# A change to a kernel

A Trainium2 kernel in raw Bass. Each change is traced through the code before it is run; then its result is given, and at the end why.

## The inputs

From the reference program:

~~~python
D_MODEL = 1024
BATCH = 1
SEQ = 512
DEPTH = 1
CTX_LEN = 256
GRID_W = 64
D_MIX = D_MODEL
D_CONV = D_MIX // 2
D_RWKV = D_MIX - D_CONV
RWKV_HEAD = 64
RWKV_HEADS = D_RWKV // RWKV_HEAD
W_LORA = 64
A_LORA = 64
G_LORA = 128
N_DIR = 2
D_FF = ((8 * D_MODEL // 3 + 127) // 128) * 128
PROJ = 3 * D_CONV + 3 * D_RWKV + W_LORA + A_LORA + G_LORA
RMS_EPS = 1e-6
GN_EPS = 64e-5
DECAY_SCALE = math.exp(-0.5)
MIX_WIDTH = D_MODEL
HG_HEADS = 4
HG_DK = 128
HG_DV = 128
HG_KEY_WIDTH = HG_HEADS * HG_DK
HG_VAL_WIDTH = HG_HEADS * HG_DV
HG_CHUNK = 64
ATT_HEADS = 8
ATT_KV_HEADS = 2
ATT_GROUP = ATT_HEADS // ATT_KV_HEADS
ATT_HD = 64
ATT_Q_WIDTH = ATT_HEADS * ATT_HD
ATT_KV_WIDTH = ATT_KV_HEADS * ATT_HD
WINDOW = 128
ATT_BLOCK = 128
HG_COLS = 2 * HG_KEY_WIDTH + 2 * HG_VAL_WIDTH
ATT_COLS = ATT_Q_WIDTH + 2 * ATT_KV_WIDTH
IN_COLS = HG_COLS + ATT_COLS
D_FF_2 = 2816
CONV_W = 3
EPS = 1e-6
_drawn_inputs = setup_inputs
def setup_inputs(seed=0):
    out = dict(first_inputs(seed))
    for name, value in second_inputs(seed + 1).items():
        if name != "x":
            out[name + "_2"] = value
    return out
def setup_inputs(seed=0):
    import zlib
    import numpy as np
    out = dict(_drawn_inputs(seed))
    spreads = {}
    factors = {'ctx': 3.706,
     'c_ctx': 8.0,
     'rw_w_up': 3.573,
     'rw_k_k': 8.0,
     'rw_k_a': 5.677,
     'rw_ln_g': 3.886,
     'rw_ln_b': 8.0,
     'ffn_conv_b': 8.0,
     'b_attn_2': 3.978,
     'hg_norm_w_2': 5.973,
     'sinks_2': 8.0,
     'norm_ffn_w_2': 3.902,
     'conv_b_2': 5.795,
     'final_norm_w_2': 2.865}
    for name, (base, spread) in spreads.items():
        noise = np.random.default_rng([zlib.crc32(name.encode()), seed]).standard_normal(out[name].shape)
        drawn = base * np.exp(spread * noise) if base else spread * noise
        out[name] = __import__('jax').numpy.asarray(drawn.astype(out[name].dtype))
    for name, factor in factors.items():
        out[name] = (out[name] * factor).astype(out[name].dtype)
    return out
~~~

## The kernel

This version passes the check below. Parts that the changes do not touch are left out, as marked.

~~~python
from contextlib import ExitStack
import numpy as np
import concourse.bass as bass
from concourse import mybir
F32 = mybir.dt.float32
F32R = mybir.dt.float32r
U32 = mybir.dt.uint32
ALU = mybir.AluOpType
ACT = mybir.ActivationFunctionType
AX = mybir.AxisListType
P = 128
D = 1024
KB = D // P
TX = 512
TC = 256
# ... lines 16 to 19 left out
GRID_W = 64
GRID_H = TX // GRID_W
# ... lines 22 to 24 left out
HD = 64
L = 64
NJ = 4
NCC, NCX = TC // L, TX // L
NC = NCC + NCX
LEVELS = 6
HC = 128
NH = 4
NB = TX // HC
# ... lines 34 to 56 left out
def constants():
# ... lines 58 to 61 left out
    def both(a):
# ... lines 63 to 79 left out
        before, upto = (t < s, t <= s) if d == 0 else (t > s, t >= s)
# ... lines 81 to 100 left out
STAGES = (("ADA1", 8, 1), ("W_IN", 8, 2), ("W_INB", 1, 3), ("W_INC", 4, 4), ("ADA2", 16, 1), ("W_OUT", 4, 2),
# ... lines 102 to 106 left out
    for _ in range(_slots):
# ... lines 108 to 118 left out
PIECE, FREED = {}, []
_n = 0
for _name, _slots, _per in STAGES:
    PIECE[_name] = _n
    for _ in range(_slots):
# ... lines 124 to 128 left out
def in_pairs(eng, n, body, peel=False):
    first = 0
    if peel:
        body(0, 0)
        body(0, 1)
        first = 1
# ... lines 135 to 139 left out
def two_blocks(nc, xT, ctxT, vec, con, band, w8, w11, lora, gup, outT):
    with ExitStack() as ctx:
# ... lines 142 to 144 left out
        def sem(*names):
            for name in names:
                s[name] = ctx.enter_context(nc.semaphore(name))
        banks = [ctx.enter_context(nc.psum_tensor(f"bank{b}", [P, 512], F32)) for b in range(8)]
# ... lines 149 to 157 left out
        rstd_c = sb("rstd_c", [P, TC])
        NARENA = 41792
# ... lines 160 to 176 left out
        def low_high(name, at, at_high, n, t):
            lo = overlay(f"{name}_lo", at, F32R, n, t)
# ... lines 179 to 187 left out
        ycv = low_high("ycv", at_px, at_n, 4, TX)
        yrw = low_high("yrw", at_s + 6 * 4 * TX, at_px + 4 * TX, 4, TX)
        w_out = pieces("w_out", 0, at_kk)
# ... lines 191 to 203 left out
            def take(self, *shape):
                n = int(np.prod(shape))
                a = self.of[:, self.at:self.at + n]
                self.at += n
                assert self.at <= NARENA, self.at
                names = " ".join(f"d{i}" for i in range(len(shape)))
                return a.rearrange(f"p ({names}) -> p {names}",
                                   **{f"d{i}": n for i, n in enumerate(shape)}) if len(shape) > 1 else a
        def vcol(name, *shape):
            o, w = VEC[name]
            a = v[:, o:o + w]
            if not shape:
                return a
            names = " ".join(f"d{i}" for i in range(len(shape)))
            return a.rearrange(f"p ({names}) -> p {names}", **{f"d{i}": n for i, n in enumerate(shape)})
# ... lines 219 to 225 left out
        def spread(a, *shape):
            return a.unsqueeze(len(a.shape)).broadcast_to([P, *shape])
        ident, ones, headones = kcol("ident"), kcol("ones"), kcol("headones")
# ... lines 229 to 242 left out
        y_conv, rT, g_lo = px[:, 0:4], px[:, 12:16], px[:, 16]
        y_sum, bonus = px[:, 4:8], px[:, 8:12]
# ... lines 245 to 259 left out
        gup_sb = Area(NARENA - 4 * P).take(4 * P)
# ... lines 261 to 266 left out
        class Scan:
# ... lines 268 to 272 left out
            def rest(self, d):
# ... lines 274 to 278 left out
                self.X, self.Y = (AS.take(NJ, L) for _ in range(2))
# ... lines 280 to 285 left out
        for d, sc in enumerate(scans):
            sc.rest(d)
        state_pad = [gates[:, d, 1, 0:2] for d in range(2)]
        unka = AS.take(NJ)
# ... lines 290 to 297 stand in the diff
        pad1 = [a.rearrange("p y x -> p (y x)")[:, 0:TX + 2] for a in pad]
        conv = [A4.take(TX) for _ in range(2)]
        silu = [A4.take(TX) for _ in range(2)]
        tap_w = [A4.take(10) for _ in range(2)]
        h_2 = Area(at_h).take(KB, TX)
        A5 = Area(0)
        qh, kh, vv, g2, aq = (A5.take(4, TX) for _ in range(5))
# ... lines 305 to 307 left out
        Z = [A5.take(NHB * HC) for _ in range(2)]
# ... lines 309 to 319 left out
        small = [[A6.take(4) for _ in range(5)] for _ in range(4)]
# ... lines 321 to 330 left out
            return slice(0 if i else HC, 2 * HC)
        sem("x_in", "ctx_in", "vec_in", "con_in", "con_in2", "lora_in", "ada_in0", "ada_in1", "ada_in2", "slot_in0", "slot_in1")
        sem("product", "taken")
        sem("silu_c", "ada_row", "ada_turned", "mod", "squares", "square_sum", "mean_sq", "root", "root_mm", "sq_acc", "normed")
# ... lines 335 to 341 stand in the diff
            sem(*(f"{n}{d}" for n in per_scan))
        sem("unka", "pad_S")
        sem("pads_clean", "gate_in", "first_tap", "conv", "silu", "val_free")
        sem("masks_in", "lb", "forget", "cum_f", "cum_scan", "keys_hg", "g_silu", "pads2")
        sem("h_d", "h_e", "h_z", "h_mm", "h_s", "h_t", "h_ec", "h_qe", "h_v_mm", "h_v", "h_k_mm", "h_k", "h_ds", "h_S",
            "h_o_mm", "h_o", "h_r_mm", "h_n")
        sem("a_s_mm", "a_ds", "a_p", "a_es", "a_pn", "a_v_mm", "a_v", "a_t_mm", "a_t", "a_o_mm", "a_o")
        sem("mix2", "out")
        sem("dve_step", "act_step", "pool_step")
        class Steps:
            def __init__(self, eng, name):
                self.eng, self.sem, self.n, self.per, self.i = eng, s[name], 0, 0, 0
            def do(self, ins):
                ins.then_inc(self.sem, 1)
                self.n += 1
            def last(self, but=0):
                self.eng.wait_ge(self.sem, self.n - but + self.per * self.i)
# ... lines 359 to 376 left out
        HALVES = (slice(0, HD), slice(HD, P))
# ... lines 378 to 388 left out
        bank = [banks[0:4], banks[4:8]]
# ... lines 390 to 399 left out
        def _(sp):
# ... lines 401 to 410 left out
            def load_stage(name, src, at, begun=0):
                g = SLOT[name]
                _, n, per = next(st for st in STAGES if st[0] == name)
# ... lines 414 to 470 left out
            for k in range(0, KB, 2):
                sp.wait_ge(s["normed"], 8 * KB + k + 2)
# ... lines 473 to 475 left out
        def _(pe):
            mm = nc.tensor.matmul
# ... lines 478 to 481 left out
            def ada_rows(w, out):
# ... lines 483 to 486 left out
                last.then_inc(s["product"], 1)
# ... lines 488 to 500 left out
            def blocks_summed(sums, src, first, last):
                for b, to in enumerate(sums):
                    ins = narrow(to, src[:, P * b:P * b + P], ones[:, 0:1], start=first, stop=last)
# ... lines 504 to 510 left out
            def root_spread(bank, at):
                for b in range(4):
                    last = nc.tensor.transpose(bank[:, P * b:P * b + P], st[:, at + b:at + b + 1].broadcast_to([P, P]), ident)
                last.then_inc(s["root_mm"], 1)
            def of_block(a, k):
                return a[k // 4][:, k % 4, :] if isinstance(a, list) else a[:, k, :]
            def split_product(out, w, n, hi, lo, k0, first, last, when=None):
                for k in range(n):
                    if when is not None:
                        pe.wait_ge(s[when[0]], when[1] + k + 1)
                    for m, (a, b) in enumerate(((0, lo), (1, hi), (0, hi))):
# ... lines 522 to 536 stand in the diff
                q = len(prods)
                def body(i, u):
                    start = isinstance(i, int) and i == 0
                    if start and u == 0 and begun:
                        return
                    if start and u == 0 and normed is not None:
                        pe.wait_ge(s["w_lo"], n0 + 2)
                        if taken > 1:
                            pe.wait_ge(s["taken"], taken)
                        paired_product([banks[c][:, 0:t] for c, (_, _, t) in enumerate(prods)], w_of[name],
                                       *prods[0][1], normed)
                        return
                    for c, (blk, (hi, lo), t) in enumerate(prods):
                        pe.wait_ge(s["w_lo"], 4 * i + n0 + 2 * u + blk + 1)
                        if not start:
                            pe.wait_ge(s["taken"], 2 * q * i + taken + q * u + c + 1 - 2 * q)
                        if before_last and (i, u, c) == (1, 1, 3):
                            pe.wait_ge(s["head_rec"], 1)
                        split_product(banks[(base + q * u + c) % (2 * q)][:, 0:t], w_of[name][blk], KB, hi, lo, 0, True, True)
                if n == 1:
                    body(0, 0)
                elif before_last:
                    body(0, 0)
                    body(0, 1)
                    body(1, 0)
                    before_last()
                    body(1, 1)
                else:
                    in_pairs(pe, n, body, peel=True)
# ... lines 566 to 573 left out
            def ffn_up(name, used, normed, beside=()):
                n0 = PIECE[name]
                def body(i, u):
                    if isinstance(i, int) and i == 0 and u == 0 and not beside:
                        pe.wait_ge(s["w_lo"], n0 + 2)
                        paired_product([banks[c][:, :] for c in range(2)], w_up, hf_hi, hf_lo, normed)
                        return
                    for c in range(2):
                        pe.wait_ge(s["w_lo"], 4 * i + n0 + 2 * u + c + 1)
                        if not (isinstance(i, int) and i == 0):
                            pe.wait_ge(s[("gate_in", "val_free")[c]], 2 * i + used + u - 1)
                        first = isinstance(i, int) and i == 0 and u == 0 and c == 0
# ... lines 586 to 590 left out
            def ffn_down(name, taken, used):
                n0 = PIECE[name]
                def tile(i, m):
# ... lines 594 to 598 left out
                    for half in range(2):
                        pe.wait_ge(s["w_lo"], 4 * i + n0 + 2 * m + half + 1)
# ... lines 601 to 624 left out
            def done(name, d, count):
                if count > 0:
                    pe.wait_ge(s[f"{name}{d}"], count)
# ... lines 628 to 757 left out
            def dx(m, d, l):
# ... lines 759 to 762 left out
                else:
                    done("Y", d, 5 * m + l - 2)
                turn = sc.Y1 if l == 2 else sc.Y
                if l < LEVELS:
                    last = tiles(lambda j, r: bank[d][2][r, 128 + 32 * j:160 + 32 * j], lambda j, r: turn[r, j, :],
                                 lambda j, r: sc.w[r, j, :])
                else:
# ... lines 770 to 775 stand in the diff
                    g = SLOT["ADA2"] + 2 * (n + 1) + u
                    slot_ready(pe, g, 0)
                    ada_rows(slot_view(g).rearrange("p (c k) m -> p c k m", c=2), banks[0][:, 2 * P * u:2 * P * u + 2 * P])
            def ada_select(n):
# ... lines 780 to 784 left out
            both = (0, 1)
            for n in range(-2, NC):
                m, q = n + 1, n + 2
                inv, prep, ada = 0 <= m < NC, q < NC, -1 <= n < 7
                if n >= 0:
                    for d in both:
                        state_in(n, d)
                if inv:
                    for d in both:
                        nx(m, d, 2)
# ... lines 795 to 800 stand in the diff
                if ada:
                    ada_parts(n)
                if 0 <= n < NC - 1:
                    for d in both:
                        state_terms(n, d)
# ... lines 806 to 811 stand in the diff
                if inv:
                    for d in both:
                        dx(m, d, 3)
                if ada:
                    ada_select(n)
# ... lines 817 to 822 stand in the diff
                    for d in both:
                        dx(m, d, 4)
                    for d in both:
                        nx(m, d, 5)
                if prep:
                    scores(q, 0)
                if inv:
                    for d in both:
# ... lines 831 to 833 left out
                if inv:
                    for d in both:
                        nx(m, d, 6)
                    for d in both:
# ... lines 838 to 864 stand in the diff
            root_spread(banks[4], 0)
            ffn_up("UP1", 0, 3 * KB)
            ffn_down("DOWN1", 43, 0)
# ... lines 868 to 883 left out
            pe.wait_ge(s["w_lo"], n_in2 + 2)
            pe.wait_ge(s["taken"], 51)
            paired_product(paired, w_in2, *h2, 4 * KB)
            def in2(t):
                pe.wait_ge(s["w_lo"], n_in2 + t + 1)
# ... lines 889 to 965 left out
            def outputs(hd):
# ... lines 967 to 971 left out
                for n in range(NB):
                    at = slice(HC * n, HC * n + HC)
                    last = mm(banks[2 + hd % 2][:, at], v_tok2[:, hd, at], sT[:, hd, at], start=True, stop=n == 0)
                    if n > 0:
                        last = mm(banks[2 + hd % 2][:, at], S_in[n][:, hd, :], qe[:, hd, at], start=False, stop=True)
                last.then_inc(s["h_o_mm"], 1)
            def output_sums():
# ... lines 979 to 981 left out
                    for n in range(NB):
                        last = narrow(banks[2][:, NB * hd + n:NB * hd + n + 1], sqg[:, hd, HC * n:HC * n + HC], ones[:, 0:1],
                                      start=True, stop=True)
# ... lines 985 to 991 stand in the diff
                    q = NB * hd + n
                    last = nc.tensor.transpose(banks[3 - hd % 2][:, HC * n:HC * n + HC], st2[:, q:q + 1].broadcast_to([P, P]),
                                               ident)
# ... lines 995 to 1020 left out
            def attended(u):
# ... lines 1022 to 1027 left out
                first = 0 if i else 1
# ... lines 1029 to 1034 left out
            def out2_begun(first, last):
                for n in range(first, last):
                    k = MIXED[n]
                    pe.wait_ge(s["normed"], 6 * KB + n + 1)
                    if n == 0:
                        pe.wait_ge(s["h_n"], NH)
                    for c in range(2):
                        for m, (a, b) in enumerate(((0, mx_lo), (1, mx_hi), (0, mx_hi))):
                            ins = mm(banks[2 + c][:, :], w_out2[c][:, a, k, :], of_block(b, k),
                                     start=n == 0 and m == 0, stop=n == KB - 1 and m == 2)
                        if n == KB - 1:
                            ins.then_inc(s["product"], 1)
# ... lines 1047 to 1051 left out
            pe.wait_ge(s["normed"], 6 * KB)
# ... lines 1053 to 1129 left out
        def _(se):
# ... lines 1131 to 1161 left out
            def split_first(name):
                for c in range(2):
                    split_up(name, 0, 0, c)
# ... lines 1165 to 1204 left out
            def take(to, bank, product, **kw):
                se.wait_ge(s["product"], product)
                act_f(to, bank, ACT.Copy, **kw).then_inc(s["taken"], 1)
# ... lines 1208 to 1263 left out
            def done(name, d, count):
                if count > 0:
                    se.wait_ge(s[f"{name}{d}"], count)
# ... lines 1267 to 1269 left out
            def update_out(n, d):
# ... lines 1271 to 1274 left out
                for e, r in enumerate(HALVES):
                    act_f(values(d, n)[r, 1 - e], four(bank[d][3], NJ * L, L)[r], ACT.Copy).then_inc(s[f"gu{d}"], 1)
            def state_padded(n, d):
# ... lines 1278 to 1280 left out
                for e, r in enumerate(HALVES):
                    act_f(state_pad[d][r, e], scans[d].S[r, n % 2], ACT.Copy).then_inc(s[f"Sp{d}"], 1)
            def decay_exps(q):
                for d, sc in enumerate(scans):
# ... lines 1285 to 1289 left out
                    act_f(sc.pe[:, :, at:at + L], sc.cum, ACT.Exp, scale=-DECAY).then_inc(s[f"pe{d}"], 1)
                    act_f(sc.plast[:, q % 3, :], sc.cum[:, :, end], ACT.Exp, scale=-DECAY).then_inc(s[f"pe{d}"], 1)
                for d, sc in enumerate(scans):
                    done("pe", d, 2 * q + 2)
                    act_f(sc.cum, sc.cum, ACT.Exp, scale=DECAY).then_inc(s[f"einv{d}"], 1)
            def tok_out(m, d):
                done("tok_mm", d, m + 1)
                done("ds_mm", d, m)
                act_f(scans[d].tok.rearrange("p j e t -> p (j e t)"), bank[d][1][:, :], ACT.Copy).then_inc(s[f"tok{d}"], 1)
            def first_result(n, d):
                done("y_mm", d, n - NCC + 1)
                at = place(d, n) - TC
                act_f(y_sum[:, :, at:at + L], four(bank[d][0], 0, L), ACT.Copy).then_inc(s[f"y_out{d}"], 1)
            def keys_in(q):
                for d in range(2):
                    done("cum", d, q)
                    for j in range(NJ):
                        ins = act_f(keys_made(d, q)[:, j, :], gates[:, d, 1, place(d, q) // L, j, :], ACT.Identity,
                                    scale=vcol("ka")[:, j:j + 1], bias=unka[:, j:j + 1])
                    ins.then_inc(s[f"kd{d}"], 1)
            se.wait_ge(s["presets"], 8)
            act_f(unka, vcol("ka"), ACT.Copy, scale=-1.0, bias=1.0).then_inc(s["unka"], 1)
            se.wait_ge(s["unka"], 1)
            keys_in(0)
            for n in range(-2, NC):
# ... lines 1315 to 1323 left out
                if q < NC:
                    decay_exps(q)
                if -1 <= n < 7:
                    se.wait_ge(s["product"], DONE[SLOT["ADA2"] + 2 * (n + 1) + 1])
                    act_f(ada_row2.rearrange("p m t -> p (m t)"), banks[0][:, :], ACT.Copy).then_inc(s["ada_row"], 1)
                if 0 <= m < NC - 1:
                    for d in range(2):
                        tok_out(m, d)
                if q + 1 < NC:
                    keys_in(q + 1)
# ... lines 1334 to 1350 stand in the diff
            root(st[:, 0:4])
            split_normed(mod[:, 3 * KB:4 * KB, 0])
            def ffn(first, up, down, taken, name):
                p0 = DONE[SLOT[up] - 1]
                def act_high(j):
                    se.wait_ge(s["val_free"], first + j + 1)
                    return act_hi[:, bass.ds(j, 1), :].rearrange("p a t -> p (a t)")
                def first_tap(i, u):
# ... lines 1359 to 1362 left out
                    act_f(conv[u].rearrange("p (y x) -> p y x", y=GRID_H), pad[u][:, 0:GRID_H, 0:GRID_W], ACT.Identity,
                          scale=tap_w[u][:, 0:1], bias=tap_w[u][:, 9:10]).then_inc(s["first_tap"], 1)
                def body(i, u, last=False):
# ... lines 1366 to 1368 left out
                    if not (start and first == 0):
                        se.wait_ge(s["conv"], first + 2 * i + u - 1)
                    if name == 1:
                        f0 = VEC["fcw"][0] + 10 * (2 * i + u)
                        act_f(tap_w[u], v[:, bass.ds(f0, 10)], ACT.Copy).then_inc(s["first_tap"], 1)
                        se.wait_ge(s["product"], p0 + 4 * i + 2 * u + 1)
                        act_f(pad[u][:, 1:1 + GRID_H, 1:1 + GRID_W],
                              banks[2 * u][:, :].rearrange("p (y x) -> p y x", y=GRID_H),
                              ACT.Copy).then_inc(s["gate_in"], 1)
# ... lines 1378 to 1381 left out
                    if not (start and u == 0):
                        j = 2 * i + u - 1
                        act_f(act_high(j), silu[1 - u], ACT.Copy).then_inc(s["act_hi"], 1)
                    if not last:
                        split_up(up, i + u, 1 - u, 1)
                    se.wait_ge(s["conv"], first + 2 * i + u + 1)
                    if not start:
                        se.wait_ge(s["act_lo"], first + 2 * i + u - 1)
                    act_f(silu[u], conv[u], ACT.Silu).then_inc(s["silu"], 1)
                    if last:
                        act_f(act_high(FB - 1), silu[u], ACT.Copy).then_inc(s["act_hi"], 1)
# ... lines 1393 to 1400 left out
                def tile(i, m, last=False):
# ... lines 1402 to 1407 left out
                    if name == 1:
                        act_f(hf_b[:, mt, :], x[:, mt, :], ACT.Square,
                              scale=vcol("fin")[:, mt]).then_inc(s["squares"], 1)
# ... lines 1411 to 1423 left out
            def taken2(t):
# ... lines 1425 to 1428 left out
                if t < 4:
                    ins = act_f(cum[:, t, :], bank, ACT.Sigmoid)
                elif t < 8:
                    ins = act_f(qh[:, t - 4, :], bank, ACT.Copy, scale=HC ** -0.5)
                elif t < 12:
                    ins = act_f(vv[:, t - 8, :], bank, ACT.Copy)
                elif t < 14:
                    ins = act_f((ak, av)[t - 12], bank, ACT.Identity, bias=bias[:, t - 8:t - 7])
                elif t < 18:
                    ins = act_f(aq[:, t - 14, :], bank, ACT.Identity, bias=bias[:, t - 14:t - 13])
                else:
                    ins = act_f(g2[:, t - 18, :], bank, ACT.Copy)
# ... lines 1441 to 1454 left out
            def softmax(u):
                hi, nm, dsk, den, esk = small[u % 4]
# ... lines 1457 to 1461 left out
            def weights_out(u):
# ... lines 1463 to 1465 left out
                first = 0 if u % NB else 1
                for g in range(2):
                    bank = banks[4 + 2 * (u % 2) + g][:, :]
                    src = bank.rearrange("p (a c t) -> p a c t", a=2, c=2)
                    if first:
                        ins = act_f(pT[u % 2][:, g, :, 1, :], src[:, :, 1, :], ACT.Copy)
                    else:
                        ins = act_f(pT[u % 2][:, g].rearrange("p a c t -> p (a c t)"), bank, ACT.Copy)
# ... lines 1474 to 1583 left out
        def _(pool):
# ... lines 1585 to 1595 left out
            def done(name, d, count):
                if count > 0:
                    pool.wait_ge(s[f"{name}{d}"], count)
# ... lines 1599 to 1680 left out
        def _(dve):
# ... lines 1682 to 1719 left out
            def low_input(low, whole, high):
                split_n[0] += 1
                dve.wait_ge(s["h_hi"], split_n[0])
                V.tensor_tensor(low, whole, high, ALU.subtract).then_inc(s["normed"], 1)
# ... lines 1724 to 1742 left out
            def low_up(name, i, u, c):
                dve.wait_ge(s["w_hi"], 4 * i + PIECE[name] + 2 * u + c + 1)
                w = w_of[name][c]
                V.tensor_tensor(w[:, 1], slot_view(SLOT[name] + u)[:, c * KB:c * KB + KB, :], w[:, 0],
                                ALU.subtract).then_inc(s["w_lo"], 1)
# ... lines 1748 to 1825 left out
            def values_out(c):
                dve.wait_ge(s["pre_mm"], NJ + c + 2)
                turned = banks[6 + c % 2][:, :].rearrange("p (j e t) -> p e j t", j=NJ, e=2)
                for e, r in enumerate(HALVES):
                    if 0 <= c + e < NC:
                        ins = V.tensor_copy((v_c[:, c + e] if c + e < NCC else v_x[:, c + e - NCC])[r, e], turned[r, e])
# ... lines 1832 to 1836 left out
            def done(name, d, count):
                if count > 0:
                    dve.wait_ge(s[f"{name}{d}"], count)
# ... lines 1840 to 1843 left out
            def running_sums(q, d):
                done("bh", d, 2 * q)
                done("kh", d, 2 * q)
                to, gate = flat(scans[d].cum), flat(gates[:, d, 0, place(d, q) // L])
                if d == 1:
                    to, gate = to[:, ::-1], gate[:, ::-1]
                V.tensor_tensor_scan(to, reset, gate, 0.0, ALU.mult, ALU.add).then_inc(s[f"cum{d}"], 1)
            def w_out(m, d, l):
# ... lines 1852 to 1855 left out
            def x_out(m, d, l):
                sc = scans[d]
                done("dx_mm", d, 5 * m + l - 1)
                add = bank[d][2][:, 128:256].rearrange("p (b t) -> p b t", t=1 << l - 1)
# ... lines 1860 to 1873 left out
            def first_level(q, d):
# ... lines 1875 to 1878 left out
                for e, r in enumerate(HALVES):
                    data = sc.nk[:, q % 2, 1 - e, :, 0:L].rearrange("p j (b e) -> p j b e", e=2)[:, :, :, 1 - d]
                    ins = V.copy_predicated(late[r], over(masky1[:, d]).bitcast(U32)[r], data[r])
                ins.then_inc(s[f"Y1{d}"], 1)
# ... lines 1883 to 1901 left out
            def second_result(n, d):
# ... lines 1903 to 1906 left out
                V.tensor_tensor(y, four(bank[d][0], 0, L), y, ALU.add).then_inc(s[f"y_out{d}"], 1)
            both = (0, 1)
            dve.wait_ge(s["gate"], 2 * NJ)
# ... lines 1910 to 1916 left out
            for n in range(-2, NC):
# ... lines 1918 to 1925 left out
                if inv:
                    for d in both:
                        x_out(m, d, 2)
                        x_turned(m, d, 2)
                if 0 <= n < NC - 1:
                    state_out(n)
                if inv:
                    for d in both:
                        w_out(m, d, 3)
                if inv:
                    for d in both:
                        x_out(m, d, 3)
                        x_turned(m, d, 3)
                if ada:
                    at = 16 + 4 * (n + 1)
# ... lines 1941 to 1949 stand in the diff
                    for d in both:
                        x_out(m, d, 4)
                        x_turned(m, d, 4)
                    for d in both:
                        w_out(m, d, 5)
                if prep:
                    scores_out(q, 0)
                if inv:
                    for d in both:
                        x_out(m, d, 5)
                    for d in both:
# ... lines 1961 to 1963 left out
                if inv:
                    for d in both:
                        w_out(m, d, 6)
                if prep:
                    for d in both:
                        first_level(q, d)
                    for d in both:
                        first_turned(q, d)
                if inv:
                    for d in both:
# ... lines 1974 to 2002 stand in the diff
                if gate is None:
                    V.tensor_tensor(xm, bank[:, :], xm, ALU.add).then_inc(s["taken"], 1)
                else:
                    V.scalar_tensor_tensor(xm, bank[:, :], mod[:, bass.ds(gate + m, 1), 0], xm, ALU.mult,
                                           ALU.add).then_inc(s["taken"], 1)
            def residual(name, gate=None, low=None, then=None, base=0):
                p0 = DONE[SLOT[name] - 1]
                def low_part(m):
                    split_n[0] += 1
                    dve.wait_ge(s["h_hi"], split_n[0])
                    V.scalar_tensor_tensor(hf_lo[:, m, :], x[:, m, :], low[:, m:m + 1], hf_hi[:, m, :], ALU.mult,
                                           ALU.subtract).then_inc(s["normed"], 1)
                for j in range(4):
                    for c in range(2):
                        m = 2 * j + c
                        if j < 3:
                            low_up(name, (j + 1) // 2, (j + 1) % 2, c)
                        elif then:
                            low_up(then, 0, 0, c)
                        residual_tile(p0 + m + 1, 0, m, banks[(base + m) % 4], gate)
                        if low is not None and m > 0:
                            low_part(m - 1)
# ... lines 2025 to 2031 stand in the diff
            token_roots()
            for c in range(2):
                low_up("UP1", 0, 0, c)
            root_spread(1)
            norm_split(gain2, mod[:, 3 * KB:4 * KB, 0], r=banks[4][:, :])
            def ffn(first, up, down, taps, per, gate=None, scale=None):
                p0 = DONE[SLOT[up] - 1]
                def body(i, u, last=False):
                    if not last:
                        low_up(up, i + u, 1 - u, 0)
                    else:
                        low_down(down, 0, 0, 0)
                    if scale is not None:
                        dve.wait_ge(s["product"], p0 + 4 * i + 2 * u + 1)
                        V.tensor_tensor(pad1[u][:, 2:2 + TX], banks[2 * u][:, :], scale, ALU.mult).then_inc(s["gate_in"], 1)
                    if first == 0:
                        dve.wait_ge(s["first_tap"], 4 * i + 2 * u + 2)
                    else:
                        dve.wait_ge(s["gate_in"], first + 2 * i + u + 1)
                        dve.wait_ge(s["silu"], first + 2 * i + u - 1)
# ... lines 2052 to 2054 left out
                    dve.wait_ge(s["silu"], first + 2 * i + u + 1)
# ... lines 2056 to 2058 left out
                    dve.wait_ge(s["product"], p0 + 4 * i + 2 * u + 2)
# ... lines 2060 to 2083 left out
            def taps_grid(i, u):
                to = conv[u].rearrange("p (y x) -> p y x", y=GRID_H)
                for n in range(1, 9):
                    if n > 1:
                        steps.last()
                    ins = V.scalar_tensor_tensor(to, pad[u][:, n // 3:n // 3 + GRID_H, n % 3:n % 3 + GRID_W],
# ... lines 2090 to 2092 left out
                ins.then_inc(s["conv"], 1)
            def taps_causal(i, u):
# ... lines 2095 to 2097 left out
                for n in range(1, 3):
                    steps.last()
                    ins = V.scalar_tensor_tensor(conv[u], pad1[u][:, n:n + TX], v[:, bass.ds(f0 + n, 1)], conv[u],
# ... lines 2101 to 2143 left out
            def scale(l):
# ... lines 2145 to 2160 left out
            def states(first, last):
                for n in range(first, last):
# ... lines 2163 to 2166 left out
                    else:
                        dve.wait_ge(s["h_S"], n)
                        for hd in range(NH):
                            ins = V.scalar_tensor_tensor(S_in[n + 1][:, hd, :], S_in[n][:, hd, :],
# ... lines 2171 to 2173 left out
            def masked(u):
                i, jj = u % NB, u // NB
                hi, nm, dsk, den, esk = small[u % 4]
# ... lines 2177 to 2193 left out
            def normalised(u):
                hi, nm, dsk, den, esk = small[u % 4]
# ... lines 2196 to 2336 left out
    w8 = np.concatenate([ada[:16], _tiles(w_in), ada[16:], _tiles(g["w_out"][0]), _tiles(up1),
                         _tiles(w_in2), _tiles(w_out2), _tiles(up2)])
# ... lines 2339 to 2390 left out
~~~

## The check

Each version is built for the chip and then run in the instruction-level simulator with its race detector on. The run must end, and the outputs must be finite and agree with the reference within bounds. A version can fail by a data race, a semaphore race, a deadlock, NaN or inf, wrong values, a read of memory that it has not written, or a refusal by the build. The simulator fills memory that was never written with NaN and refuses most reads of bytes that still belong to an earlier tile.

## Change 1, to the kernel above

~~~diff
--- before.py
+++ after.py
@@ -290,8 +290,12 @@
         ada_row2 = AS.take(4, P)
         assert AV.at <= 9 * TT and AS.at <= NARENA - 4 * P
         A3 = Area(staged + 6144)
-        yst, yc, ysq, y_free, y_free2, y_free3, y_rwkv = (A3.take(4, TX) for _ in range(7))
-        yst = yst[:, 0, 0:8 * NJ].rearrange("p (b j h) -> p b j h", b=4, j=NJ)
+        yst_wide, yc, ysq, y_free, y_free2, y_free3, y_rwkv = (A3.take(4, TX) for _ in range(7))
+        yst_wide = yst_wide.rearrange("p b (j t) -> p b j t", j=NJ)
+        yst = rstd_c[:, 8:8 + 8 * NJ].rearrange("p (b j h) -> p b j h", b=4, j=NJ)
+        gate_gain = rT
+        y_means = [banks[b] for b in (0, 3, 4, 7)]
+        gate_banks = [banks[b] for b in (1, 5, 2, 6)]
         assert (staged, A3.at) == (at_n, at_s + 7 * 4 * TX)
         A4 = Area(0, ffn_sb)
         pad = [A4.take(GRID_H + 2, GRID_W + 2) for _ in range(2)]
@@ -335,7 +339,7 @@
         sem("w_hi", "w_lo", "h_f", "h_hi", "act_hi", "act_lo")
         sem("silu_pad", "head_sq", "head_sum", "head_rec", "head_root", "low_tanh", "conv_ready", "presets", "rkr",
             "z_mm", "gate", "pre_mm", "pre_out")
-        sem("y_mean", "y_centred", "y_root_mm", "g_sig", "gate_mm", "mixed")
+        sem("y_mean", "y_centred", "y_root_mm", "g_sig", "gate_mm", "gate_gain", "gate_bonus", "y_gated", "mixed")
         per_scan = ("cum", "pe", "einv", "kt", "rt", "bh", "kd", "kh", "nk_mm", "nk", "tok_mm", "tok", "Sp",
                     "gu_mm", "gu", "ds_mm", "S", "y_mm", "y_out", "nx_mm", "w", "dx_mm", "X", "Y1", "Y")
         for d in range(2):
@@ -522,15 +526,17 @@
                         ins = mm(out, w[:, a, k, :], of_block(b, k0 + k),
                                  start=first and k == 0 and m == 0, stop=last and k == n - 1 and m == 2)
                 ins.then_inc(s["product"], 1)
+            def paired_block(outs, ws, hi, lo, normed, k):
+                pe.wait_ge(s["normed"], normed + k + 1)
+                for out, w in zip(outs, ws):
+                    for m, (a, b) in enumerate(((0, lo), (1, hi), (0, hi))):
+                        ins = mm(out, w[:, a, k, :], of_block(b, k), start=k == 0 and m == 0,
+                                 stop=k == KB - 1 and m == 2)
+                    if k == KB - 1:
+                        ins.then_inc(s["product"], 1)
             def paired_product(outs, ws, hi, lo, normed):
                 for k in range(KB):
-                    pe.wait_ge(s["normed"], normed + k + 1)
-                    for out, w in zip(outs, ws):
-                        for m, (a, b) in enumerate(((0, lo), (1, hi), (0, hi))):
-                            ins = mm(out, w[:, a, k, :], of_block(b, k), start=k == 0 and m == 0,
-                                     stop=k == KB - 1 and m == 2)
-                        if k == KB - 1:
-                            ins.then_inc(s["product"], 1)
+                    paired_block(outs, ws, hi, lo, normed, k)
             def stage(name, prods, taken, normed=None, before_last=None, base=0, begun=False):
                 n0 = PIECE[name]
                 n = next(st[1] for st in STAGES if st[0] == name)
@@ -770,6 +776,11 @@
                     last = tiles(lambda j, r: bank[d][2][r, 128 + 32 * j:160 + 32 * j], lambda j, r: sc.w6[r, j, :],
                                  lambda j, r: side(sc.Y[r, j, :], l, 1 - d))
                 last.then_inc(s[f"dx_mm{d}"], 1)
+            def gate_products(first, last):
+                pe.wait_ge(s["g_sig"], 1)
+                for j in range(first, last):
+                    mm(gate_banks[j][:, :], gup_sb[:, j * P:(j + 1) * P], g_lo, start=True,
+                       stop=True).then_inc(s["gate_mm"], 1)
             def ada_parts(n):
                 done("nk", 0, 2 * n + 4)
                 for u in range(2):
@@ -795,6 +806,10 @@
                 if n >= 0:
                     for d in both:
                         updates(n, d)
+                if n == NC - 1:
+                    for d in both:
+                        done("Y", d, 5 * NC)
+                    gate_products(2, NJ)
                 if inv:
                     for d in both:
                         dx(m, d, 2)
@@ -806,6 +821,8 @@
                 if inv:
                     for d in both:
                         nx(m, d, 3)
+                if n == NC - 2:
+                    gate_products(0, 1)
                 if 0 <= m < NC - 1:
                     for d in both:
                         turned(m, d)
@@ -817,6 +834,8 @@
                 if n >= NCC:
                     for d in both:
                         results(n, d)
+                if n == NC - 2:
+                    gate_products(1, 2)
                 if inv:
                     for d in both:
                         nx(m, d, 4)
@@ -838,27 +857,36 @@
                         dx(m, d, 6)
             for d in both:
                 pe.wait_ge(s[f"y_out{d}"], NCX)
-            pe.wait_ge(s["g_sig"], 1)
             for j in range(NJ):
-                mm(banks[j][:, :], headones, y_sum[:, j, :], start=True, stop=True).then_inc(s["y_mean"], 1)
-            for j in range(NJ):
-                mm(banks[4 + j][:, :], gup_sb[:, j * P:(j + 1) * P], g_lo, start=True,
-                   stop=True).then_inc(s["gate_mm"], 1)
+                mm(y_means[j][:, :], headones, y_sum[:, j, :], start=True, stop=True).then_inc(s["y_mean"], 1)
+            mixed = ([ycv[0], yrw[0]], [ycv[1], yrw[1]])
+            def out_block(k):
+                paired_block([banks[1 + c][:, :] for c in range(2)], w_out, *mixed, 2 * KB, k)
+            def root_wide(j):
+                pe.wait_ge(s["head_root"], 2 + j)
+                for b in range(4):
+                    last = nc.tensor.transpose(banks[4 + j][:, P * b:P * b + P], yst_wide[:, b, j, :], ident)
+                last.then_inc(s["y_root_mm"], 1)
+            pe.wait_ge(s["w_lo"], PIECE["W_OUT"] + 2)
+            pe.wait_ge(s["gate_gain"], NJ)
+            pe.wait_ge(s["gate_bonus"], NJ)
+            out_block(0)
             for j in range(NJ):
                 pe.wait_ge(s["head_sq"], NJ + j + 1)
                 for b in range(4):
                     last = narrow(banks[0][:, 8 * b + 2 * j:8 * b + 2 * j + 2], ysq[:, j, P * b:P * b + P], headpair,
                                   start=True, stop=True)
             last.then_inc(s["head_sum"], 1)
-            pe.wait_ge(s["head_root"], 2)
-            for j in range(NJ):
-                for b in range(4):
-                    for e, r in enumerate(HALVES):
-                        last = mm(banks[j][r, P * b:P * b + P], yst[:, b, j, e:e + 1].broadcast_to([P, HD]), ident,
-                                  start=True, stop=True)
-                last.then_inc(s["y_root_mm"], 1)
-            pe.wait_ge(s["normed"], 3 * KB)
-            stage("W_OUT", [(c, ([ycv[0], yrw[0]], [ycv[1], yrw[1]]), TX) for c in range(2)], 35)
+            out_block(1)
+            root_wide(0)
+            out_block(2)
+            root_wide(1)
+            out_block(3)
+            root_wide(2)
+            root_wide(3)
+            for k in range(NJ, KB):
+                out_block(k)
+            stage("W_OUT", [(c, mixed, TX) for c in range(2)], 35, base=1, begun=True)
             sum_rest(acc_out, 1)
             sum_last(hf[:, KB - 1, :], 3 * KB)
             pe.wait_ge(s["root"], 3)
@@ -985,7 +1013,7 @@
                 last.then_inc(s["head_sum"], 1)
             def roots_spread(hd):
                 if hd < 2:
-                    pe.wait_ge(s["head_root"], 3)
+                    pe.wait_ge(s["head_root"], 6)
                 else:
                     pe.wait_ge(s["h_n"], hd - 1)
                 for n in range(NB):
@@ -1334,17 +1362,29 @@
                 if NCC <= n < NCC + NCX // 2:
                     for d in range(2):
                         first_result(n, d)
+                if n == NC - 2:
+                    for d in range(2):
+                        done("kh", d, 2 * NC)
+                        done("rt", d, NCX)
+                    for j in range(4):
+                        act_f(ycv[0][:, j, :], y_conv[:, j, :], ACT.Copy).then_inc(s["h_hi"], 1)
+                    split_first("W_OUT")
+            for d in range(2):
+                done("rt", d, NCX)
+            for j in range(NJ):
+                se.wait_ge(s["gate_bonus"], j + 1)
+                act_f(gate_gain[:, j, :], gate_banks[j][:, :], ACT.Copy,
+                      scale=vcol("lng")[:, j:j + 1]).then_inc(s["gate_gain"], 1)
             for d in range(2):
                 se.wait_ge(s[f"y_mm{d}"], NCX)
             se.dma_start(x[:, :, :], xT).then_inc(s["x_in"], 16)
-            for j in range(4):
-                act_f(ycv[0][:, j, :], y_conv[:, j, :], ACT.Copy).then_inc(s["h_hi"], 1)
             for j in range(NJ):
                 se.wait_ge(s["y_centred"], j + 1)
                 act_f(ysq[:, j, :], yc[:, j, :], ACT.Square).then_inc(s["head_sq"], 1)
             se.wait_ge(s["head_rec"], 2)
-            act_f(yst, yst, ACT.Sqrt).then_inc(s["head_root"], 1)
-            split_first("W_OUT")
+            for j in range(NJ):
+                act_f(yst_wide[:, :, j, :].rearrange("p b (h t) -> p b h t", t=HD), spread(yst[:, :, j, :], 4, 2, HD),
+                      ACT.Sqrt).then_inc(s["head_root"], 1)
             split_input([yrw[0][:, j, :] for j in range(NJ)], [y_rwkv[:, j, :] for j in range(NJ)], "mixed", 0)
             squares_split("W_OUT", 35, hf)
             split_first("UP1")
@@ -1941,9 +1981,19 @@
                     dve.wait_ge(s["ada_turned"], n + 3)
                     V.tensor_tensor(mod[:, at:at + 4, :], banks[4][:, 0:8].rearrange("p (m c) -> p m c", c=2),
                                     spread(vcol("adab")[:, at:at + 4], 4, 2), ALU.add).then_inc(s["mod"], 1)
+                if n == NC - 1:
+                    for c in range(2):
+                        low_up("W_OUT", 0, 0, c)
+                    for j in range(NJ):
+                        dve.wait_ge(s["gate_mm"], j + 1)
+                        V.scalar_tensor_tensor(bonus[:, j, :], bonus[:, j, :], vcol("lnb")[:, j:j + 1], gate_banks[j][:, :],
+                                               ALU.add, ALU.mult).then_inc(s["gate_bonus"], 1)
                 if n >= NCC + NCX // 2:
                     for d in both:
                         second_result(n, d)
+                if n == NC - 2:
+                    for j in range(4):
+                        low_input(ycv[1][:, j, :], y_conv[:, j, :], ycv[0][:, j, :])
                 if inv:
                     for d in both:
                         w_out(m, d, 4)
@@ -1974,29 +2024,30 @@
                         y_last(m, d)
             for j in range(NJ):
                 dve.wait_ge(s["y_mean"], j + 1)
-                V.scalar_tensor_tensor(yc[:, j, :], banks[j][:, :], -1.0 / HD, y_sum[:, j, :], ALU.mult,
+                V.scalar_tensor_tensor(yc[:, j, :], y_means[j][:, :], -1.0 / HD, y_sum[:, j, :], ALU.mult,
                                        ALU.add).then_inc(s["y_centred"], 1)
+            def y_gated(j):
+                dve.wait_ge(s["y_centred"], j + 1)
+                dve.wait_ge(s["gate_gain"], j + 1)
+                V.tensor_tensor(gate_gain[:, j, :], gate_gain[:, j, :], yc[:, j, :], ALU.mult).then_inc(s["y_gated"], 1)
+            y_gated(0)
             dve.wait_ge(s["head_sum"], 2)
             steps.do(V.tensor_scalar(yst, banks[0][:, 0:8 * NJ].rearrange("p (b j h) -> p b j h", b=4, j=NJ), 1.0 / HD,
                                      GN_EPS, ALU.mult, ALU.add))
             steps.last()
             V.reciprocal(yst, yst).then_inc(s["head_rec"], 1)
+            y_gated(1)
             for j in range(NJ):
                 dve.wait_ge(s["y_root_mm"], j + 1)
-                steps.do(V.scalar_tensor_tensor(yc[:, j, :], yc[:, j, :], vcol("lng")[:, j:j + 1], banks[j][:, :],
-                                                ALU.mult, ALU.mult))
+                dve.wait_ge(s["y_gated"], j + 1)
+                steps.do(V.tensor_tensor(gate_gain[:, j, :], gate_gain[:, j, :], banks[4 + j][:, :], ALU.mult))
+                if j + 2 < NJ:
+                    y_gated(j + 2)
                 steps.last()
-                steps.do(V.scalar_tensor_tensor(yc[:, j, :], yc[:, j, :], vcol("lnb")[:, j:j + 1], bonus[:, j, :],
-                                                ALU.add, ALU.add))
-                steps.last()
-                dve.wait_ge(s["gate_mm"], j + 1)
-                V.tensor_tensor(y_rwkv[:, j, :], banks[4 + j][:, :], yc[:, j, :], ALU.mult).then_inc(s["mixed"], 1)
-            for c in range(2):
-                low_up("W_OUT", 0, 0, c)
-            for j in range(4):
-                low_input(ycv[1][:, j, :], y_conv[:, j, :], ycv[0][:, j, :])
-            for j in range(NJ):
-                low_input(yrw[1][:, j, :], y_rwkv[:, j, :], yrw[0][:, j, :])
+                V.tensor_tensor(y_rwkv[:, j, :], gate_gain[:, j, :], bonus[:, j, :], ALU.add).then_inc(s["mixed"], 1)
+                if j > 0:
+                    low_input(yrw[1][:, j - 1, :], y_rwkv[:, j - 1, :], yrw[0][:, j - 1, :])
+            low_input(yrw[1][:, NJ - 1, :], y_rwkv[:, NJ - 1, :], yrw[0][:, NJ - 1, :])
             def residual_tile(p0, p, m, bank, gate):
                 dve.wait_ge(s["product"], p0 + p)
                 xm = x[:, m, :] if isinstance(m, int) else x[:, bass.ds(m, 1), :].rearrange("p a t -> p (a t)")
@@ -2025,7 +2076,7 @@
                 if low is not None:
                     low_part(KB - 1)
             dve.wait_ge(s["x_in"], 32)
-            residual("W_OUT", gate=2 * KB)
+            residual("W_OUT", gate=2 * KB, base=1)
             steps.do(V.scalar_tensor_tensor(gain2[:, :], mod[:, 4 * KB:5 * KB, 0], 1.0, vcol("n2"), ALU.add,
                                             ALU.mult))
             steps.last()
~~~

### Trace

1. Hunks in order.
- Setup: `yst` moves to `rstd_c[:, 8:40]`; `yst_wide` takes all of A3's first 4×TX; `gate_gain = rT` (px 12:16); means go to banks 0,3,4,7 and gates to banks 1,5,2,6.
- Semaphores `gate_gain`, `gate_bonus`, `y_gated` are added.
- PE: `paired_block` is factored out; `gate_products` is issued at n=10 (j=0, then j=1) and n=11 (j=2,3).
- PE tail: W_OUT's first pair is interleaved by block into banks 1,2; roots come from transposes into banks 4..7; `stage(..., base=1, begun=True)`.
- `roots_spread` waits 6 instead of 3.
- ACT: ycv high parts and `split_first("W_OUT")` move to n=10; `gate_gain` copies follow the loop; Sqrt becomes four instructions.
- DVE: ycv low parts at n=10, W_OUT low parts and `gate_bonus` at n=11, new tail arithmetic, residual with `base=1`.

2. Algebra. Old: (yc·lng·root + lnb + bonus)·gate. New: `gate_bonus` is (bonus+lnb)·gate, `gate_gain` is gate·lng, times yc, times root, plus bonus. These are equal. Each DVE instruction has at most one PSUM input. ACT reads PSUM and writes SBUF, which is legal.

3. Root layout. `spread(yst[:, :, j, :], 4, 2, HD)` unsqueezes [P,4,2] at axis 3 to [P,4,2,1] and broadcasts to [P,4,2,64]. The output `yst_wide[:, :, j, :]` is [P,4,128], split (h t) with t=64, so shapes agree. The transpose of `yst_wide[:, b, j, :]` puts head h on partitions 64h..64h+63 and token on columns 128b.., as the two half matmuls did. fp32 goes into fp32 PSUM.

4. `head_root` count. The passing code had the first block's root bring it to 2 and later code wait 3, so one increment precedes. Now four increments take it 1→5; `root_wide(j)` waits 2+j, giving 2..5. The next user waits 6 = 5+1. Any further wait on it lies in lines left out.

5. Is bank 1 free at n=10 for gate 0? NC=12, so m=11 and `turned` (0<=m<11) is not run. The last whole-bank use is the scores for q=11, after tok for m=10, which `tok_out` copied to `scans[d].tok`. `state_terms(10)` precedes this point on PE and consumes that tok; its wait is in omitted lines. Bank 5 is the same case, later. No prep runs since q=12.

6. Banks 2 and 6 at n=11: `done("Y", d, 5 * NC)`. dx at l waits 5m+l-2, so five increments a chunk; 60 covers `y_last(11)` and hence the last reads of columns 128:256. m=12 gives no inversion, so nothing later in the loop writes dx there. `results` and `update_out` use banks 0 and 3 of each scan.

7. Deadlock at n=10? DVE's `low_input` waits h_hi from ACT's copies. ACT waits kh 24 and rt 8. All 12 chunks were prepared by n=9 (q=11), whose scores needed them. Neither needs anything DVE issues after `low_input`; DVE's `state_out(10)` is earlier in its queue. At n=11 DVE waits w_hi (ACT at n=10) and gate_mm 3,4. PE issues those after `updates(11)`, which precedes `results(11)`; `second_result(11)` comes later on DVE, so no cycle appears in the printed lines.

8. Is early writing of `ycv[0]`, W_OUT and `gate_gain` safe? The A3 assert gives at_s = at_n+6144, so `ycv[0]` at at_n and yst_wide at at_s are apart. Piece 1 at at_kk is fenced by kh 24, if that area holds the keys. Piece 0 at arena word 0 is written behind the same waits: which data lies there at n=10 is in omitted lines, so this stays open.
`ycv[1]` overlays y_conv in place: ACT's high copy is awaited through h_hi before DVE writes it.

9. h_hi and normed order: ycv 4 then yrw 4, on both engines, as before. `paired_block` waits 16+k+1: k=0 needs 17, k=3 needs 20, k=4 needs 21, after `mixed`. w_lo is awaited before `out_block(0)`.

10. Tail banks. `out_block(0)` writes banks 1,2 after gate_gain 4 and gate_bonus 4, so both readers of all gate banks are finished. Means at 0,3,4,7 wait y_out 8 on each scan. Head sums overwrite bank 0 after head_sq, which follows y_centred. Roots in 4 and 7 follow all four centred reads, through the head_sq waits; roots in 5,6 follow the gate waits. Closed.

11. Stage with base=1: body(0,0) returns; body(0,1) uses (1+2+c)%4 = 3,0, without a taken wait. Bank 3 was read before y_centred. Bank 0's sums were read before head_rec, then head_root, which `root_wide` awaited. At i=1,u=0,c=0: waits taken 36, bank 1; the residual's m=0 used (1+0)%4 = 1. Middle m=3 uses bank 0, and m=7 bank 0, matching. Product increments: two from k=7, then six; total eight as before.

12. DVE same-engine dependences, since the drain does not make a read after write safe. `y_gated(j)` waits y_centred and gate_gain. The root multiply waits y_gated j+1. The add waits `steps.last()`. Is bonus read unordered after its DVE rewrite? ACT waits gate_bonus j+1 before incrementing gate_gain, and DVE waits gate_gain j+1, so the chain closes it. `y_gated(j+2)` touches other rows.

13. Other waits: ACT order is gate_gain, squares, Sqrt, split_input; PE needs exactly that order. `yst` in `rstd_c` is a separate tensor of 256 columns; 8..39 fits, and `head_rec` orders ACT's read. `yrw[0]` overlays y_sum: its writes follow mixed, hence every centred read. g_sig is now needed at n=10; its increment is in unprinted lines, and no printed line after the loop raises it.

14. Weighing: counts, banks, arithmetic and same-engine orders close. The riskiest access is the early write of W_OUT piece 0 and `ycv[0]` over arena storage during the last two chunks; the fences `done("kh", d, 2 * NC)` and `done("rt", d, NCX)` close the key part, while word 0 stays unseen. If it failed, a data race would be the likeliest form. The forecast is a pass.

Verdict before the run: it passes the check (chance of passing: 75 in 100).

### Result

The version passed the check. It also gave the right result on a Trainium2 chip.

## Why change 1 passed

A near version failed with a data race:

~~~text
PsumBankConflict: PSUM bank conflict (core 0): Activation READ(bank1) and the earlier DVE READ(bank1) both use PSUM bank 1, partitions 0-31, and nothing orders them: the earlier instruction is DVE instruction #666 and engine Activation is only synchronized with DVE instructions through #663.
[cut]
~~~

From that version to this one:

~~~diff
--- before.py
+++ after.py
@@ -1373,5 +1373,5 @@
                 done("rt", d, NCX)
             for j in range(NJ):
-                se.wait_ge(s["gate_mm"], j + 1)
+                se.wait_ge(s["gate_bonus"], j + 1)
                 act_f(gate_gain[:, j, :], gate_banks[j][:, :], ACT.Copy,
                       scale=vcol("lng")[:, j:j + 1]).then_inc(s["gate_gain"], 1)
~~~

The easiest place to break is the pair of readers on each gate bank. DVE computes `gate_bonus` from `gate_banks[j]` and ACT copies the same bank into `gate_gain`. The Trainium skill's PSUM page says two engines must not access one bank and quadrant at once, two reads included. Neither read changes data, so an ordinary write/read check would not show this.

ACT's `se.wait_ge(s["gate_bonus"], j + 1)` keeps it right. The increment sits on DVE's own reading instruction for row j, and that instruction waited `gate_mm` j+1. So ACT starts after both the matmul and the DVE read.

The near version waited `gate_mm` there, which orders ACT only after PE. Its message reports ACT READ(bank1) against DVE READ(bank1), with DVE known only through #663 while the read is #666. Bank 1 is `gate_banks[0]`, so the pair is likely the row 0 copy and the row 0 `gate_bonus` instruction. PE refills banks 1 and 2 in `out_block(0)` only after `gate_gain` and `gate_bonus` both reach `NJ`.

The trace in hindsight. The forecast was right, but its reasons only partly cover the real risk. Step 12 quotes the deciding chain, "ACT waits gate_bonus j+1 before incrementing gate_gain", yet uses it for the SBUF rows of `bonus`. Step 10 treats both readers only against PE's later writes. No step asks whether ACT and DVE may read a gate bank together. Step 14 names the early arena writes as riskiest instead.

Steps 5, 8 and 13 rested on left-out lines: the consumer of the last tok, what lies at arena word 0, and where `g_sig` rises. The pass, with the race detector on, settles those doubts for the simulator. The chip run separately gave right values.

To carry over. When a change makes two engines read one PSUM bank and quadrant, check that the second reader is ordered after the first reader's completion, directly or through a chain of waits, and not only after the matmul that filled the bank.
